# A change to a kernel

A Trainium2 kernel in raw Bass. Each change is traced through the code before it is run; then its result is given, and at the end why.

## The inputs

From the reference program:

~~~python
D_MODEL = 2048
BATCH = 1
SEQ = 256
DEPTH = 1
DEC_BATCH = 8
DEC_SEQ = 4
PAST_LEN = 2048
PAGE_SIZE = 128
GDN_HEADS = 8
GDN_DK = 128
GDN_DV = 128
GDN_CONV = 4
MLSTM_HEADS = 8
MLSTM_DK = 128
MLSTM_DV = 128
D_FF = 5632
FFN_CONV = 3
CHUNK = 64
EPS = 1e-6
GDN_QK = GDN_HEADS * GDN_DK
GDN_V = GDN_HEADS * GDN_DV
GDN_QKV = 2 * GDN_QK + GDN_V
ML_QK = MLSTM_HEADS * MLSTM_DK
ML_V = MLSTM_HEADS * MLSTM_DV
ML_QKV = 2 * ML_QK + ML_V
IN_SIZES = (GDN_QKV, GDN_V, GDN_HEADS, GDN_HEADS, ML_QKV, MLSTM_HEADS, MLSTM_HEADS, ML_V, D_MODEL, D_MODEL)
IN_COLS = sum(IN_SIZES)
kernel_name = 'hybrid_gdn_mlstm_convffn_step'
~~~

The reference program's inputs, by name, type and shape:

~~~text
x_prompt: float32 [1, 256, 2048]
x_sample: float32 [8, 4, 2048]
state_gdn_conv: float32 [1, 8, 3, 3072]
state_gdn_S: float32 [1, 8, 8, 128, 128]
state_ml_C: float32 [1, 8, 8, 128, 128]
state_ml_n: float32 [1, 8, 8, 128]
state_ml_m: float32 [1, 8, 8]
state_ffn_conv: float32 [1, 8, 2, 11264]
norm_mix_w: float32 [1, 2048]
w_in: float32 [1, 2048, 12320]
gdn_conv_w: float32 [1, 4, 3072]
gdn_A_log: float32 [1, 8]
gdn_dt_bias: float32 [1, 8]
gdn_norm_w: float32 [1, 128]
w_branch_a: float32 [1, 1024, 2048]
ml_b_i: float32 [1, 8]
ml_b_f: float32 [1, 8]
w_branch_b: float32 [1, 1024, 2048]
w_out: float32 [1, 2048, 2048]
norm_ffn_w: float32 [1, 2048]
w_up: float32 [1, 2048, 11264]
ffn_conv_w: float32 [1, 3, 11264]
w_down: float32 [1, 5632, 2048]
norm_final_w: float32 [2048]
~~~

## The kernel

This version passes the check below. Parts that the changes do not touch are left out, as marked.

~~~python
import itertools
import concourse.bass as bass
from concourse import mybir
from concourse.alu_op_type import AluOpType as ALU
from contextlib import ExitStack
P = 128
F32 = mybir.dt.float32
F32R = mybir.dt.float32r
ACT = mybir.ActivationFunctionType
EPS = 1e-6
NEG = -1e30
SIG_MIN = -40.0
# ... lines 13 to 29 left out
    def after(self, name, r=0):
        return self.sem, r * len(self.names) + self.names.index(name) + 1
# ... lines 32 to 43 left out
def build(nc, a, o):
# ... lines 45 to 54 left out
    GC, QKV = a["gdn_conv_w"].shape[1:]
# ... lines 56 to 95 left out
    with ctx:
# ... lines 97 to 214 left out
        k4 = sx.put("k_sample_4", [P, P])
# ... lines 216 to 220 left out
        S, rr = sy.put("S", [P, P]), sy.put("resid", [P, P])
# ... lines 222 to 261 left out
        pm = ctx.enter_context(nc.psum_tensor("mixer", [P, 4, NG], F32))
# ... lines 263 to 287 left out
        prep_d = Steps(sem("prep_dve"), " ".join(f"cv{t}{j}" for j in range(1, GC) for t in range(3))
                       + " sql d0 d1 d2 bd1 bd2 k q ke qe bv0 bv1 bv2 at1 at2 n0a n0b xt0 xt0s x0 x0s pt1 pt2 n1a n1b n2 xx1s xx1 xt1s xt1 "
                       + " ".join(f"n{l + 1} xx{l} xt{l}" for l in LEVELS[1:-1]) + " xx5 xt5a xt5b xx6a xx6b")
        prep_p = Steps(sem("prep_pool"), "la lb sq ec1 ec2 k4 kq0 kq1 x4")
        prep_t = Steps(sem("prep_pe"), "last norm tr kk kq trs " + " ".join(f"p{l} xx{l}" for l in LEVELS) + " p6 xx6")
# ... lines 293 to 523 left out
        def _(pool):
# ... lines 525 to 579 left out
            def put_old(h):
                if h >= 2:
                    pool.wait_ge(*prep_d.after("cv23", h - 2))
                    pool.wait_ge(*prep_a.after("c2", h - 2))
                    pool.wait_ge(*prep_p.after("lb", h - 2))
# ... lines 585 to 587 left out
            def prepare(h):
# ... lines 589 to 593 left out
                pool.tensor_copy(g_last[:, 0:3 * GPAD].rearrange("p (t s) -> p t s", t=3), g[:, :, TP:TP + GPAD]).then_inc(*prep_p.done("la"))
                pool.tensor_copy(g_last[:, 3 * GPAD:].rearrange("p (t b s) -> p t b s", t=3, s=GPAD),
                                 seqs3(g[:, :, GPAD + TP:], GS, L, GS)).then_inc(*prep_p.done("lb"))
                yield 5
                pool.wait_ge(*prep_a.after("si2", h))
                pool.tensor_tensor(sq[:], qkv[:, 0:2], qkv[:, 0:2], ALU.mult).then_inc(*prep_p.done("sq"))
# ... lines 600 to 603 left out
                pool.tensor_copy(ec[:, 0:NCH].unsqueeze(2), seqs(grow[:, 1, 0:TP], CH, CH - 1, CH)).then_inc(*prep_p.done("ec1"))
                pool.tensor_copy(ec[:, NCH:].unsqueeze(2), seqs(grow[:, 1, TP:T], L, L - 1, L)).then_inc(*prep_p.done("ec2"))
                yield 11
                pool.wait_ge(*prep_d.after("k", h))
                if h:
                    pool.wait_ge(*prep_t.after("trs", h - 1))
                pool.tensor_copy(in_four(k4[:]), fourfold(qkv[:, 1, TP:T])).then_inc(*prep_p.done("k4"))
                pool.wait_ge(*prep_d.after("qe", h))
                if h:
                    pool.wait_ge(*scan_t.after("ksS", h - 1))
                for s in range(2):
                    pool.tensor_copy(own_kq(s), kq[:, s, TP:T].rearrange("p (g h l) -> p g h l", h=2, l=L)).then_inc(*prep_p.done(f"kq{s}"))
# ... lines 616 to 618 left out
                pool.wait_ge(*prep_d.after("xt1s", h))
# ... lines 620 to 623 left out
                pool.tensor_copy(in_four(x4[0:TS]), fourfold(xx[0:TS, 1, TP:T])).then_inc(*prep_p.done("x4"))
# ... lines 625 to 639 left out
            def mlstm(i):
# ... lines 641 to 643 left out
                else:
                    for steps in (prep_d, prep_a, prep_t, scan_d, scan_a, scan_t):
# ... lines 646 to 713 left out
        def _(act):
# ... lines 715 to 783 left out
            def prepare(h):
# ... lines 785 to 789 left out
                for steps in (prep_d, prep_p, prep_t):
# ... lines 791 to 805 left out
                act.wait_ge(*prep_d.after("cv23", h))
# ... lines 807 to 814 left out
                act.wait_ge(*prep_p.after("sq", h))
                nc.scalar.activation(sq_hi[:], sq[:], ACT.Copy).then_inc(*prep_a.done("sqh"))
                yield 8
                act.wait_ge(*prep_d.after("d2", h))
# ... lines 819 to 822 left out
                act.wait_ge(*prep_p.after("sq", h))
# ... lines 824 to 833 left out
                if h + 1 < H:
                    act.wait_ge(*prep_d.after("qe", h))
                    act.wait_ge(*prep_p.after("ec2", h))
# ... lines 837 to 891 left out
            def mlstm_first():
                yield 0
                for steps in (prep_d, prep_a, prep_p, prep_t, scan_d, scan_a, scan_p, scan_t):
# ... lines 895 to 1086 left out
        def _(dve):
# ... lines 1088 to 1194 left out
            def evacuate(t):
# ... lines 1196 to 1198 left out
                if kind == "g" and m < 3:
# ... lines 1200 to 1202 left out
                    if i >= 2:
                        dve.wait_ge(*prep_a.after("c2", i - 2))
                        dve.wait_ge(*prep_p.after("lb", i - 2))
# ... lines 1206 to 1221 left out
                else:
                    if m == 0 and i == 0:
                        for steps in (prep_a, prep_p, prep_t):
# ... lines 1225 to 1237 left out
            def prepare(h):
                x4, kq, qe, ke, pt, kg, bv, xx, ec = handed[h % 2]
                q_, k_, v_ = (qkv[:, t] for t in range(3))
                def d(name, instruction, then=False):
                    instruction.then_inc(*prep_d.done(name))
                    if then:
                        step(prep_d, name, h)
# ... lines 1245 to 1249 left out
                for j in range(1, GC):
                    yield j - 1
                    if j == 1:
                        for steps in (prep_a, prep_t, prep_p):
                            dve.wait_ge(*steps.before(h))
                    for t in range(3):
                        if j == 1:
                            dve.wait_ge(*prep_a.after(f"c{t}", h))
                        else:
                            step(prep_d, f"cv{t}{j - 1}", h)
# ... lines 1260 to 1276 left out
                dve.wait_ge(*prep_p.after("sq", h))
# ... lines 1278 to 1282 left out
                step(prep_d, "q", h)
# ... lines 1284 to 1295 left out
                step(prep_d, "bd2", h)
                for (n, cc), name in zip(halves, ("at1", "at2")):
                    d(name, tt(at_[0:n, cc], pm[0:n, 2, cc], bd[0:n, cc], ALU.mult))
                step(prep_d, "at2", h)
# ... lines 1300 to 1305 left out
                step(prep_d, "xt0s", h)
# ... lines 1307 to 1311 left out
                step(prep_d, "pt2", h)
                for (n, cc), name in zip(halves, ("n1a", "n1b")):
                    d(name, tt(part(nt1, n, cc), part(at_, n, cc), level(1, n), ALU.mult))
                for l in LEVELS:
# ... lines 1316 to 1324 left out
                    if l == 1:
                        step(prep_d, "xx1s", h)
                        d("xt1s", nc.vector.transpose(xx[0:TS, 1, TP:T], xx[0:TS, 0, TP:T]))
                    step(prep_d, f"xx{l}", h)
# ... lines 1329 to 1368 left out
            def mlstm_first():
                yield 0
                for steps in (prep_a, prep_p, prep_t, scan_a, scan_p, scan_t):
# ... lines 1372 to 1571 left out
        def _(pe):
# ... lines 1573 to 1587 left out
                last.then_inc(*st_t.done(f"x{f}"))
            def product(out, w_hi, w_lo, x_hi, x_lo, start, stop):
                mm(out, w_hi, x_hi, start=start, stop=False)
                mm(out, w_hi, x_lo, start=False, stop=False)
                return mm(out, w_lo, x_hi, start=False, stop=stop)
            def gates_rows():
                for b in range(3):
                    yield b
                    for f in range(4 * b + 4 if b else 0, 4 * b + 8):
                        turn_x(f)
                yield 7
                pe.wait_ge(rows_in, 16 * 9)
                turn(pm[:, 0, 0:GC * 3 * H], w_rows[:], GC * 3 * H)
                turn(pm[:, 0, 128:128 + 2 * KT], norm_rows_2[:], 2 * KT)
                turn(pm[:, 0, 256:256 + NB * H], n_rows[:], NB * H).then_inc(*st_t.done("consts"))
                for t in range(6):
                    n = 4 * OLD
                    last = turn(pm[:, t // 3 + 1, t % 3 * n:(t % 3 + 1) * n], conv_rows[:, t], n)
                last.then_inc(*st_t.done("old"))
                yield 9
                pe.wait_ge(*st_d.after("diag"))
                for c in range(2):
                    mm(pm[:, 0, c * P:(c + 1) * P], ones[:], diag[:, c], start=True, stop=True)
                for m in range(4):
                    last = mm(pm[:, 0, TP:T], ones[:], diag[:, 2, m * TS:(m + 1) * TS], start=m == 0, stop=m == 3)
                last.then_inc(*st_t.done("r"))
                for b in range(4):
                    yield 9 + b
                    pe.wait_ge(*st_d.after(f"smlo{b}"))
                    for k in range(4 * b, 4 * b + 4):
                        last = product(pm[:, 3, 0:T], sm_hi[:, k], sm_lo[:, k], h_hi[:, k], h_lo[:, k], k == 0, k == KT - 1)
                    last.then_inc(*st_t.done(f"small{b}"))
                yield 20
                pe.wait_ge(consts, N_CONST)
                def columns(bank, rows, last_4):
                    for q, t in enumerate(rows):
                        for n, t0, c in PARTS:
                            at0, in_ = (3 * q + c) * H, t[:, t0:t0 + n]
                            if c == 2 and q == len(rows) - 1:
                                n, in_ = P, last_4
                            last = turn(bank[0:n, at0:at0 + H], in_, H)
                    return last
                pe.wait_ge(*gate_d.after("gl2"))
                pe.wait_ge(*gate_a.after("er"))
                columns(pm[:, 2], (g_row[:, 0], g_row[:, 2], e_row[:]), e4[:]).then_inc(*gate_t.done("cols"))
                yield 39
                pe.wait_ge(*gate_d.after("ksc"))
                columns(pm[:, 3], (c_row[:], sw_row[:]), sw4[:]).then_inc(*gate_t.done("cols2"))
            def prepare(h):
                x4, kq, qe, ke, pt, kg, bv, xx, ec = handed[h % 2]
                q_, k_, v_ = (qkv[:, t] for t in range(3))
                yield 1
                pe.wait_ge(*prep_p.after("lb", h))
                pe.wait_ge(*prep_d.before(h))
                turn(pm[0:3 * NR, 0, 0:P], g_last[:], P).then_inc(*prep_t.done("last"))
                yield 9
                pe.wait_ge(*prep_d.after("sql", h))
                pe.wait_ge(*prep_a.after("lr", h))
                for t in range(2):
                    mm(pm[:, t, 0:T], ones[:].bitcast(F32R), sq_hi[:, t], start=True, stop=False)
                    last = mm(pm[:, t, 0:T], ones[:].bitcast(F32R), sq_lo[:, t], start=False, stop=True)
                last.then_inc(*prep_t.done("norm"))
                yield 12
                pe.wait_ge(*prep_d.after("q", h))
                for t, src in ((0, k_), (1, v_)):
                    for n, t0, c in PARTS[:2 + t]:
                        last = turn(pm[0:n, t, c * P:(c + 1) * P], src[:, t0:t0 + n], P)
                last.then_inc(*prep_t.done("tr"))
                if h == 0:
                    pe.wait_ge(*gate_d.after("nbB"))
                for n, t0, c in PARTS:
                    cc = slice(t0, t0 + n)
                    if c == 2:
                        pe.wait_ge(*prep_p.after("k4", h))
                    last = mm(pm[:, 2, cc], k4[:] if c == 2 else k_[:, cc], k_[:, cc], start=True, stop=True)
                last.then_inc(*prep_t.done("kk"))
                yield 13
                pe.wait_ge(*prep_a.after("kg1", h))
                for n, t0, c in PARTS:
                    cc = slice(t0, t0 + n)
# ... lines 1668 to 1675 stand in the diff
                    nt = (nt0, nt1)[l % 2]
                    parts = PARTS if l == 1 else PARTS[:2]
                    if l == 1:
                        pe.wait_ge(*prep_d.after("n1b", h))
                    else:
                        pe.wait_ge(*prep_d.after(f"xx{l - 1}", h))
                    for n, t0, c in parts:
                        cc = slice(t0, t0 + n)
                        last = mm(pm[0:n, 2, cc], nt[0:n, cc], xx[0:n, 0, cc], start=True, stop=True)
                    last.then_inc(*prep_t.done(f"p{l}"))
                    yield 2 * l + 14
                    pe.wait_ge(*prep_a.after(f"psb{l}", h))
                    if l > 1:
                        pe.wait_ge(*prep_d.after(f"xt{l - 1}", h))
                    for n, t0, c in parts:
                        cc = slice(t0, t0 + n)
                        last = mm(pm[0:n, 0, cc], xx[0:n, 1, cc], psb[0:n, cc], start=True, stop=True)
                    last.then_inc(*prep_t.done(f"xx{l}"))
                yield 25
                pe.wait_ge(*prep_d.after("xx5", h))
                for c in range(NCH):
                    last = mm(pm[:, 2, 64 * c:64 * c + 64], at_[:, P * c:P * c + P], xx[:, 0, P * c:P * c + 64], start=True, stop=True)
                last.then_inc(*prep_t.done("p6"))
                yield 26
                pe.wait_ge(*prep_a.after("psb6", h))
                pe.wait_ge(*prep_d.after("xt5b", h))
                mm(pm[:, 1, 0:P], psb[:, 0:P], of_chunks(xx[:, 1, 0:TP])[:, :, 64:], start=True, stop=True)\
                    .then_inc(*prep_t.done("xx6"))
            def scan(h):
                x4, kq, qe, ke, pt, kg, bv, xx, ec = handed[h % 2]
                c0, c1 = slice(0, P), slice(P, TP)
                yield 0
                pe.wait_ge(*prep_d.after("xx6b", h))
                pe.wait_ge(*scan_d.before(h))
                pe.wait_ge(*scan_a.before(h))
                mm(bw[:, 0:P], xx[:, 1, c0], bv[:, 0], start=True, stop=True).then_inc(*scan_t.done("T0"))
                yield 1
                if h == 0:
                    pe.wait_ge(*gate_d.before(1))
                pe.wait_ge(*scan_a.after("vn0", h))
                mm(bo[:, c0], vn[0][:], pt[:, c0], start=True, stop=True)
                mm(bu[:, 0:P], kg[:, 0], vn[0][:], start=True, stop=True).then_inc(*scan_t.done("u0"))
                yield 3
                pe.wait_ge(*scan_d.after("S0", h))
                mm(bw[:, P:2 * P], ke[:, c1], S[:], start=True, stop=True).then_inc(*scan_t.done("k1"))
                yield 5
                pe.wait_ge(*scan_d.after("R1", h))
                mm(bw[:, 2 * P:3 * P], xx[:, 1, c1], rr[:], start=True, stop=True).then_inc(*scan_t.done("T1"))
                yield 6
                pe.wait_ge(ss_in, 16 * (h + 1))
                pe.wait_ge(*prep_p.after("kq1", h))
                for h2 in range(2):
                    for g in range(NB // 2):
                        last = mm(bu[g * TS:(g + 1) * TS, 2 * P:3 * P], kqs[:, 2 * g + h2], ss[:, 2 * g + h2], start=h2 == 0, stop=h2 == 1)
                last.then_inc(*scan_t.done("ksS"))
                yield 8
                pe.wait_ge(*scan_a.after("ks_s", h))
                mm(bo[:, c1], S[:], qe[:, c1], start=True, stop=False)
                mm(bo[:, c1], vn[1][:], pt[:, c1], start=False, stop=True)
                mm(bu[:, P:2 * P], kg[:, 1], vn[1][:], start=True, stop=True).then_inc(*scan_t.done("u1"))
                yield 9
                mm(bw[:, 3 * P:], tok_k[:], kqS[:], start=True, stop=True).then_inc(*scan_t.done("trS"))
                yield 11
                pe.wait_ge(*scan_d.after("rs", h))
                pe.wait_ge(*prep_p.after("x4", h))
                mm(bu[:, 3 * P:], x4[:], r_s[:], start=True, stop=True).then_inc(*scan_t.done("TS"))
                yield 13
                pe.wait_ge(*scan_a.after("vn_s", h))
                mm(bo[:, TP:T], vn_s[:], pt[:, TP:T], start=True, stop=False)
                mm(bo[:, TP:T], kqS[:], tok_q[:], start=False, stop=True).then_inc(*scan_t.done("oS"))
                yield 15
                pe.wait_ge(*scan_a.after("sqo", h))
                mm(bw[:, 0:T], ones[:], sqo[:], start=True, stop=True).then_inc(*scan_t.done("nrm"))
                yield 18
                pe.wait_ge(*scan_p.after("vnm", h))
                pe.wait_ge(*scan_a.after("rs1", h))
                for k, bank in enumerate((bu, bw)):
                    r = slice(k * TS, (k + 1) * TS)
                    mm(bank, kg[r, 2], vnm[r].rearrange("p b v -> p (b v)"), start=True, stop=True).then_inc(*scan_t.done(f"Ss{k + 1}"))
            def mlstm(i):
                q_t, k_t, v_t = (one(zm, s * H + i) for s in range(3))
                yield 0
                if i == 0:
                    for steps in (prep_d, prep_a, scan_d, scan_a, scan_p):
# ... lines 1760 to 2008 left out
~~~

## The check

Each version is built for the chip and then run in the instruction-level simulator with its race detector on. The run must end, and the outputs must be finite and agree with the reference within bounds. A version can fail by a data race, a semaphore race, a deadlock, NaN or inf, wrong values, a read of memory that it has not written, or a refusal by the build. The simulator fills memory that was never written with NaN and refuses most reads of bytes that still belong to an earlier tile.

## Change 1, to the kernel above

~~~diff
--- before.py
+++ after.py
@@ -1668,8 +1668,6 @@
                     last = mm(pm[:, 0, cc], k4[:] if c == 2 else k_[:, cc], q_[:, cc], start=True, stop=True)
                 last.then_inc(*prep_t.done("kq"))
                 yield 14
-                pe.wait_ge(*prep_d.after("bv2", h))
-                pe.wait_ge(*prep_p.after("k4", h))
                 turn(pm[:, 1, 3 * P:], k4[:], P).then_inc(*prep_t.done("trs"))
                 for l in LEVELS:
                     yield 2 * l + 13
~~~

### Trace

1. The single hunk sits in PE `prepare(h)`, between `yield 14` and the `trs` transpose. It removes two waits:
   - `pe.wait_ge(*prep_d.after("bv2", h))`, on the DVE preparation semaphore.
   - `pe.wait_ge(*prep_p.after("k4", h))`, on the Pool preparation semaphore.
   The following instruction is unchanged: `turn(pm[:, 1, 3 * P:], k4[:], P)`. It reads SBUF `k4` and writes PSUM bank 1, columns 384 to 511. No increment, shape or index changes.

2. Sizes. TP is 256 and TS is 8 * 4 = 32, so T is 288. `pm` is `[P, 4, NG]` in F32. A transpose of width P at column 3 * P ends at column 512, so slot `pm[:, t]` is one 2 KiB bank of 512 fp32 columns.

3. Is `k4` still complete when `trs` reads it? The writer is Pool: `pool.tensor_copy(in_four(k4[:]), ...)` with `.then_inc(*prep_p.done("k4"))`. Earlier on the same PE queue, the `kk` loop runs over PARTS, and at its c == 2 trip it executes `pe.wait_ge(*prep_p.after("k4", h))`. That comes before `kk`, `kq` and `trs`, with the same h and the same threshold. The second removed wait repeats it, on the first head, a middle head and the last alike.

4. Is `k4` overwritten too early? For h >= 1, Pool waits `prep_t.after("trs", h - 1)` before rewriting it. The `trs` increment remains on the transpose, so this direction holds.

5. What did the `bv2` wait protect? The `tr` block runs `for t, src in ((0, k_), (1, v_))`. For t = 1 it takes PARTS[:3] and writes `pm[0:n, 1, c * P:...]`: columns 0-127, 128-255 and 256-383 of bank 1. These are the token-major v tiles, ending with `tr`. The DVE names that follow `q ke qe` are `bv0 bv1 bv2`. The scan uses `bv[:, 0]` as the value operand. The bodies of the bv steps are left out (lines 1284 to 1295), but these names match the three parts of v, whose only printed source in token layout is bank 1.

6. Do those columns overlap with `trs`? The bytes are disjoint: 0 to 383 against 384 to 511. The bank is the same, and `trs` covers partitions 0-127, so every quadrant of a bv read is shared. The Trainium skill's PSUM page says that a TensorE write and a VectorE read in one bank and quadrant at once collide even at disjoint columns, without arbitration. Disjoint columns do not close the question.

7. Can another wait on PE imply `bv2`? Between `tr` and `trs` the printed waits are these:
   - `gate_d.after("nbB")`, only when h == 0; it concerns gates.
   - `prep_p.after("k4", h)`. Pool gets there through `prep_d.after("k", h)`, and `k` precedes bv0 in the DVE list; it waits `qe` only after k4. No bv is covered.
   - `prep_a.after("kg1", h)`. This protects bank 0, where k tiles sit in columns 0-255 and `kq` is about to be written. The ACT body near it is partly left out. The printed ACT waits on DVE there are `d2` and `qe`; both precede bv0.
   Thus no printed path carries `bv2` to PE.

8. Run for h = 0. PE signals `tr`; DVE may start bv0 on bank 1 and ACT may start on bank 0. PE issues the three `kk` products into bank 2, waits kg1, issues `kq` into bank 0, then transposes into bank 1. DVE may still be in bv1 or bv2, or late after qe. A middle head, h = 3, and the last, h = 7, have the same waits with larger thresholds. PE program order orders `tr` before `trs`, yet says nothing about DVE readers.

9. Do later waits help? `prep_d.after("n1b", h)` at l = 1 does imply bv2, but it comes after `trs` on the queue. It protects `p1`, not the transpose.

10. Is there a deadlock or semaphore fault? Removing waits adds no cycle, and every increment remains. The later `kq`, `p{l}` and `xx{l}` waits are untouched. Values would probably remain right in a lucky timing, since the columns differ.

11. Weighing. The k4 removal is redundant. The bv2 removal leaves DVE reads of bank 1 and a PE write to bank 1 with no printed order between them. The remaining doubt is an unseen ACT wait before kg1 that might cover bv2. The expected first failure is a PSUM bank conflict between `trs` and the bv reads, reported as a data race.

Verdict before the run: it fails with a data race (chance of passing: 12 in 100).

### Result

The version failed with a data race.

~~~text
PsumBankConflict: PSUM bank conflict (core 0): PE WRITE(mixer) and the earlier DVE READ(mixer) both use PSUM bank 5, partitions 0-31, and nothing orders them: the earlier instruction is DVE instruction #131 and engine PE is only synchronized with DVE instructions through #122.
Prior Instruction I-6619 : DVE TensorScalarPtr out=[dt.float32@bv_0_150_set+256:[[384, 32], [1, 128]]] in=[dt.float32@mixer_set+768:[[2048, 32], [1, 128]], dt.float32@token_cols_95_set+40:[[120, 32], [1, 1]]] op0=AluOpType.mult reverse0=False op1=AluOpType.bypass reverse1=False apply_transpose=False is_tensor_scalar_addr=False is_scalar_tensor_tensor=False is_tensor_tensor_scan=False negate_second_output=False  update:S[prep_dve]++1
Current Instruction I-12121 :  PE Matmult out=[dt.float32@mixer_set+896:[[2048, 128], [1, 128]]] in=[dt.float32@ident_85_set:[[128, 128], [1, 128]], dt.float32@k_sample_4_161_set:[[128, 128], [1, 128]]] start_tensor_calc=True stop_tensor_calc=True is_transpose=True tile_size=(128, 128) tile_position=(0, 0)  update:S[prep_pe]++1
~~~

## Trying a fix

Steps 6 and 11 found it: the DVE read at mixer+768 is bank 1's column 256, bv2; the transpose writes mixer+896, column 384. PE knows DVE only through #122, not #131. Only the removed bv2 wait is at fault; PE needs it before trs.

~~~diff
--- before.py
+++ after.py
@@ -1669,4 +1669,5 @@
                 last.then_inc(*prep_t.done("kq"))
                 yield 14
+                pe.wait_ge(*prep_d.after("bv2", h))
                 turn(pm[:, 1, 3 * P:], k4[:], P).then_inc(*prep_t.done("trs"))
                 for l in LEVELS:
~~~

The restored wait orders every bv read of bank 1 before the trs write, for each head. The k4 wait stays out: the kk loop already waits for the same count on the same queue. The wait adds no increment, space or new cycle, since the passing version held it at this place. The small remaining risk is a checker that needs the repeated k4 wait, which program order makes unlikely. Chance of passing: 97 in 100.

The patched version passed the check.

The pass confirms that one restored wait is enough and that the second `k4` wait can stay out; the patched version was not run on a chip. The patch cures the fault by real order and gives up the half of the change that removed `bv2`, with any overlap of the transpose and the bv reads. "every bv read of bank 1" guesses at left-out lines for bv0 and bv1: the message shows one read.

## Why change 1 failed

The deciding rule is in the message and in the Trainium skill's PSUM page: two engines in one bank and quadrant need an order even when their columns are disjoint. Before the change, `pe.wait_ge(*prep_d.after("bv2", h))` gave it. On a chip the harm comes when the two overlap in time: a `PSUM_COLLISION` error and likely wrong values in the read. Not run there.

The trace in hindsight. Both forecasts were right: the change failed as a data race and the patched version passed. Steps 6 and 7 decided the case, and both hold for head 0, where the message stands. Step 7 lists only the waits of `prepare(h)`: the lines that drive these generators are left out, so PE instructions and waits of other generators may stand at `yield 13` and `yield 14`.

Step 2 took NG as 512 although its definition is left out; the message's row step of 2048 elements, four slots of 512, confirms it. Step 5 inferred the bv reads from names, and the message confirms the third one. Step 7 rested partly on unprinted ACT lines before `kg1`; the message's count of what PE is synchronized with settles that doubt for head 0. Step 8 is wrong that heads 3 and 7 have the same waits: `gate_d.after("nbB")` is waited for only at h == 0. The run stopped at its first conflict, so it does not show whether later heads would conflict too. Step 3 called the k4 wait redundant, and the patched version, which passed without it, agrees. Why that count stops at #122 cannot be derived from the printed lines.

To carry over. When a wait before a PSUM access is removed, list the other engines' pending reads and writes in the same bank and quadrants, whichever columns they touch, and check that another wait before the access, on the engine that makes it, covers the last of them on each engine.
